# A change to a kernel

A Trainium2 kernel in raw Bass for eight cores. Each change is traced through the code before it is run; then its result is given, and at the end why.

## The inputs

From the reference program:

~~~python
D_MODEL = 1024
BATCH = 1
SEQ = 512
DEPTH = 1
CHUNK = 64
Q_BLOCK = 128
D_MIX = D_MODEL
DIFF_HEADS = 4
DIFF_QK_DIM = 64
DIFF_V_DIM = 2 * DIFF_QK_DIM
DIFF_WIDTH = DIFF_HEADS * DIFF_V_DIM
MLA_HEADS = 4
MLA_Q_RANK = 256
MLA_KV_RANK = 128
MLA_NOPE_DIM = 128
MLA_ROPE_DIM = 64
MLA_QK_DIM = MLA_NOPE_DIM + MLA_ROPE_DIM
MLA_V_DIM = 128
MLA_WIDTH = MLA_HEADS * MLA_V_DIM
ROPE_THETA = 10000.0
REL_BUCKETS = 32
REL_MAX_DIST = 128
RMS_EPS = 1e-6
NEG_INF = -1e30
COL_DIFF_Q = DIFF_HEADS * 2 * DIFF_QK_DIM
COL_DIFF_K = DIFF_HEADS * 2 * DIFF_QK_DIM
COL_DIFF_V = DIFF_WIDTH
COL_MLA_CQ = MLA_Q_RANK
COL_MLA_CKV = MLA_KV_RANK
COL_MLA_KR = MLA_ROPE_DIM
COL_GATE = D_MIX
IN_COLS = COL_DIFF_Q + COL_DIFF_K + COL_DIFF_V + COL_MLA_CQ + COL_MLA_CKV + COL_MLA_KR + COL_GATE
ML_HEADS = 4
ML_HEAD_DIM = 256
ML_W = ML_HEADS * ML_HEAD_DIM
ML_CHUNK = 64
SC_W = D_MODEL
CONV_K = 3
SB_HEADS = 16
SB_HEAD_DIM = 64
SB_W = SB_HEADS * SB_HEAD_DIM
SB_BLOCK = 128
N_BRANCH = 3
def setup_inputs(seed=0):
    out = dict(first_inputs(seed))
    for name, value in second_inputs(seed + 1).items():
        if name != "x":
            out[name + "_2"] = value
    return out
def setup_inputs(seed=0):
    import zlib
    import numpy as np
    out = dict(_drawn_inputs(seed))
    spreads = {}
    factors = {'ada_b': 3.335,
     'diff_q_norm': 8.0,
     'diff_k_norm': 6.876,
     'diff_lambda': 4.624,
     'diff_sub_norm': 2.951,
     'mla_q_a_norm': 8.0,
     'mla_kv_a_norm': 7.912,
     'mla_q_norm': 8.0,
     'mla_k_norm': 8.0,
     'ml_norm_g_2': 18.099,
     'norm_mlp_g_2': 9.589,
     'norm_final_g_2': 23.374}
    for name, (base, spread) in spreads.items():
        noise = np.random.default_rng([zlib.crc32(name.encode()), seed]).standard_normal(out[name].shape)
        drawn = base * np.exp(spread * noise) if base else spread * noise
        out[name] = __import__('jax').numpy.asarray(drawn.astype(out[name].dtype))
    for name, factor in factors.items():
        out[name] = (out[name] * factor).astype(out[name].dtype)
    return out
~~~

## The kernel

This version passes the check below. Parts that the changes do not touch are left out, as marked.

~~~python
import math
from contextlib import ExitStack
import numpy as np
import concourse.bass as bass
from concourse import mybir
F32 = mybir.dt.float32
F32R = mybir.dt.float32r
BF16 = mybir.dt.bfloat16
I32 = mybir.dt.int32
ALU = mybir.AluOpType
ACT = mybir.ActivationFunctionType
AX = mybir.AxisListType.X
P = 128
SEQ = 512
D = 1024
TT = SEQ // P
KT = D // P
HK = 4
CH = 512
N_CORES = 8
OWN = SEQ // N_CORES
OWN0 = SEQ - OWN
# ... lines 23 to 25 left out
SPLIT = 2
# ... lines 27 to 35 left out
N_BIAS, EARLY_BIAS, MID_BIAS = SEQ // 32, 5, 11
# ... lines 37 to 54 left out
def shape_constants():
# ... lines 56 to 59 left out
    for j, (_, b) in enumerate(STEPS):
# ... lines 61 to 72 left out
def core_constants(core):
    at = np.arange(SEQ)
# ... lines 75 to 80 left out
    return {
        "k_mask": mask.reshape(P, 2 * TT * OWN),
        "k_rows": np.broadcast_to(rows.reshape(1, 2 * SEQ), (MLH, 2 * SEQ)),
    }, np.tile(past[OWN0 - HALO:OWN0].astype(np.float32), P // HALO).reshape(P, 1)
def build_program(nc, A):
    ctx = ExitStack()
    with ctx:
        build(nc, A, ctx)
# ... lines 89 to 100 left out
def chunk_plan(A):
# ... lines 102 to 105 left out
    add("latent", A["w_in"], 1536, "T", "act", ncols=448)
    for i in range(3):
        add("qkv"[i], A["w_in"], CH * i, "T", "act")
    for i in range(2):
        add("gate", A["w_in"], 1984 + CH * i, "T", "act")
    for i in range(2):
        add("out1", A["w_out"], CH * i, "T", "dve", reverse=True, tiles=TT - 1)
    for i in range(2):
        add("sbk", A["w_in_2"], SB_COL + D + CH * i, "F", "act")
    for i in range(2):
        add("sbv", A["w_in_2"], SB_COL + 2 * D + CH * i, "T", "act")
    h, freed = 0, {"act": 0, "dve": 0}
    for c in plan:
        c["first"], h = h, h + c["halves"]
        c["end"] = h
# ... lines 121 to 127 left out
IF_COL = 4 * D
N_PIECES = 4
PIECE_K = KT // N_PIECES
def group_plan(A):
    w2 = A["w_in_2"]
# ... lines 133 to 136 left out
    groups = [wide("mlq", w2, ML_COL), wide("sbq", w2, SB_COL), wide("wkT", A["w_kT"], 0), wide("mlo", w2, ML_COL + 3 * D),
              wide("scc", w2, SC_COL + D), wide("scu", w2, SC_COL + 2 * D), wide("scb", w2, SC_COL)]
    groups += [wide("gsc", w2, GATE_COL + D), wide("gml", w2, GATE_COL), wide("gsb", w2, GATE_COL + 2 * D),
               wide("psc", A["w_sc_proj"], 0), wide("mlv", w2, ML_COL + 2 * D), wide("pml", A["w_ml_proj"], 0),
               wide("psb", A["w_sb_proj"], 0), wide("out2", A["w_out_2"], 0)]
    up = [wide(f"up{g}", A["w_up"], GRP * g) for g in range(4)]
    down = [wide(f"down{g}", A["w_down"], 0, GRP * g) for g in range(4)]
    return groups + [up[0], up[1], down[0], up[2], down[1], up[3], down[2], down[3]]
def build(nc, A, ctx):
    top = [(nc.sbuf_base + 31) // 32 * 32]
    def at(name, shape, dt=F32, offset=None):
        size = (int(np.prod(shape[1:])) * (2 if dt == BF16 else 4) + 31) // 32 * 32
        if offset is None:
            offset = top[0]
            top[0] += size
        assert offset + size <= nc.sbuf_usable_end, (name, offset, size)
        return nc.alloc_sbuf_tensor_at(name, shape, dt, offset=offset)
# ... lines 154 to 157 left out
            t = at(name, shape, dt, self.o)
            self.o += (int(np.prod(shape[1:])) * (2 if dt == BF16 else 4) + 31) // 32 * 32
            return t
    def sem(name):
        return ctx.enter_context(nc.semaphore(name))
    raw = [at(f"raw{i}", [P, HK * CH]) for i in range(RAW)]
    w_hi_at = top[0]
    w_hi = [at(f"w_hi{i}", [P, HK, CH], F32R) for i in range(SPLIT)]
    w_lo = [at(f"w_lo{i}", [P, HK, CH], F32R) for i in range(SPLIT)]
    cols = at("cols", [P, N_COLS + P + 8])
    ident, four = cols[:, N_COLS:N_COLS + P], cols[0:4, N_COLS + P:]
    tri = at("tri", [P, P], F32R)
    neg_ones = at("neg_ones", [P, P], F32R)
    ones = at("ones", [P, P])
    neg_half = at("neg_half", [P, 64])
    stat = at("stat", [P, 64])
    rstd = at("rstd", [P, 64])
    mod = at("mod", [P, 24])
    scale_cols = at("scale_cols", [P, 8])
    neg_lam = at("neg_lam", [P, 1])
    sub_cols = at("sub_cols", [P, 1])
    rstd_x = at("rstd_x", [P, TT])
# ... lines 180 to 186 stand in the diff
    X = at("residual", [P, TT, D])
    S1 = top[0]
    g1 = at("g1", [P, TT, D], F32, S0)
    r = Region(S0)
    wuq, wuk, wuv = r("wuq", [P, 2, 768]), r("wuk", [P, 512]), r("wuv", [P, 512])
    latT = r("latT", [P, 3, SEQ])
    r = Region(S1)
    cosb, sinb = r("cos", [P, TT, 32]), r("sin", [P, TT, 32])
    keys_at = r.o
    keys, lim_c = r("keys", [P, SEQ]), r("lim_c", [P, TT])
    pro = r.o
    dv, vm = r("dv", [P, TT, 512]), r("vm", [P, TT, 512])
    dq_at = r.o
    dq, dk = r("dq", [P, TT, 512]), r("dk", [P, TT, 512])
    mixed = at("mixed", [P, TT, D], F32, dq_at)
    qm_at = r.o
    qm, km = r("qm", [P, TT, 4, MQK]), r("km", [P, TT, 4, MQK])
    h1_at = r.o
    H1h, H1l = r("h1_hi", [P, KT, SEQ], F32R), r("h1_lo", [P, KT, SEQ], F32R)
    sq_m = at("sq_m", [P, 8, MQK], F32, r.o)
    latent = r("latent", [P, TT, 448])
    rt = [r(f"rt{i}", [P, TT, 32]) for i in range(4)]
# ... lines 209 to 211 left out
    places = r("places", [P, SEQ + P + TT], I32)
    keys_i, thr_i, pos_i = places[:, 0:SEQ], places[:, SEQ:SEQ + P], places[:, SEQ + P:]
    begin, later = r("early", [P, N_EARLY]), r("later", [P, N_LATER])
    lev, place, relb = begin[:, 0:P], begin[:, P:P + 4], begin[:, P + 4:]
    tri_in, lam_row, freq = later[:, 0:P], later[:, P:P + 256], later[:, P + 256:]
    d4 = r("d4", [P, 4])
    wb, wb_part = r("wb", [P, 2, 32]), r("wb_part", [P, 3, 2, 32], BF16)
    lim_i = r("lim_i", [P, P], I32)
    thr, lim = r("thr", [P, P]), r("lim", [P, P])
    steps = r("steps", [P, STEP_RING, SEQ], BF16)
    bias_out = r("bias_out", [P, BIAS_RING, SEQ])
    lam_t = r("lam_t", [P, 128])
    lim_ci = r("lim_ci", [P, TT], I32)
    pos_f = r("pos_f", [P, TT])
    ang, turns, turns2, red = (r(n, [P, TT * 32]) for n in ("ang", "turns", "turns2", "red"))
    sq_scr = r("sq_scr", [P, D])
    c_pad = r("c_pad", [P, 8, 32])
    mod_row = r("mod_row", [P, 2 * D])
    assert r.o <= h1_at
    tmp_n1 = at("tmp_n1", [P, 5, SEQ], F32, h1_at + 2 * KT * SEQ * 4)
    r = Region(qm_at)
    bias = r("bias", [P, 4, SEQ])
# ... lines 234 to 240 stand in the diff
    nmax, sums, rsum = r("nmax", [P, 4]), r("sums", [P, 4]), r("rsum", [P, 4])
    nmax2, sums2, rsum2 = r("nmax2", [P, 4]), r("sums2", [P, 4]), r("rsum2", [P, 4])
    mask, ATM, gate_sum = r("mask", [P, TT, SEQ]), r("ATM", [P, 2, 4, P]), r("gate_sum", [P, D])
    LM = [r(f"LM{i}", [P, SEQ]) for i in range(3)] + [at("LM3", [P, SEQ], F32, keys_at)]
    r = Region(qm_at)
    PAST = SEQ - P
    M1h, M1l = r("m1_hi", [P, KT, PAST], F32R), r("m1_lo", [P, KT, PAST], F32R)
    assert r.o <= h1_at
    sq2_at = r.o
    r = Region(S1)
    Hh, Hl = r("h_hi", [P, KT, SEQ], F32R), r("h_lo", [P, KT, SEQ], F32R)
    post = r.o
    r = Region(post)
    sbk, sbv = r("sbk", [P, KT, SEQ]), r("sbv", [P, TT, D])
    rows_at = r.o
    m1_own = at("m1_own", [P, KT, P], F32, rows_at)
    gif = r("gif", [36, SEQ])
    gf, gx, gF, gM = (r(n, [MLH, SEQ]) for n in ("gf", "gx", "gF", "gM"))
    rows = Region(rows_at)
    gates = [rows(f"sig_{n}", [P, CH]) for n in ("sc", "ml", "sb")]
    conv_at = rows.o
    sc_c, sc_zT = rows("sc_c", [P, CH]), rows("sc_zT", [P, CH])
    assert rows.o <= r.o
    sc_halo = at("sc_halo", [P, GRP * HALO // P], F32, conv_at)
    conv_a, conv_b = (at(f"conv_{n}", [P, KT, OWN], F32, conv_at + 2048 * i) for i, n in enumerate("ab"))
    gf_at = Region(rows_at + 4 * SEQ)
    m_diag, em, em2 = gf_at("m_diag", [MLH, MLH * OWN]), gf_at("em", [MLH, OWN]), gf_at("em2", [MLH, 2 * OWN])
    assert gf_at.o <= rows_at + 8 * SEQ
# ... lines 269 to 286 left out
    vrow = at("vrow", [MLH, 2, SEQ], F32, rows_at - 8 * SEQ)
    r1 = Region(qt_at)
    r1.o += 4 * D
    gate_row, otmp = r1("gate_row", [P, D]), r1("otmp", [P, 2, CH])
    diag = r1("diag", [P, TT, P])
    sq2 = at("sq2", [P, D], F32, sq2_at)
    assert sq2_at + 4 * D <= rows_at
# ... lines 294 to 298 left out
    u_ml, uT_ml = r("u_ml", [P, 2, D]), r("uT_ml", [P, KT, 2, P])
# ... lines 300 to 307 left out
    r = Region(w_hi_at)
# ... lines 309 to 320 left out
    bank = [psum[:, i, :] for i in range(8)]
    bias_d = nc.dram_tensor("bias_scratch", [16, P, SEQ], F32).ap()
    plan, groups = chunk_plan(A), group_plan(A)
    N_HALVES = plan[-1]["end"]
# ... lines 325 to 333 left out
    b_end = sum(c["halves"] for c in plan[:6])
    e_end = plan[7]["end"]
# ... lines 336 to 342 left out
    for h, count in zip(range(e_end + SPLIT, N_HALVES + SPLIT), (4, 4, 4, 4, 4, 8, 6, 2)):
# ... lines 344 to 348 left out
    fill_of = {f: n for n, f in enumerate(fills)}
    slot_buf, slot_from = list(raw), [0] * RAW
    def slots(name, offset, *from_pieces):
        count = len(from_pieces)
        for i, piece in enumerate(from_pieces):
# ... lines 354 to 356 left out
    W_LO = slots("w_lo", w_hi_at + 8192 * SPLIT, piece_at["mlv"], piece_at["mlv"] + 3)
# ... lines 358 to 364 left out
    W_HI = slots("w_hi", w_hi_at, piece_at["up1"] + 3, piece_at["down0"])
# ... lines 366 to 383 left out
    B = chunks("latent", "q", "k", "v", "gate", "gate")
# ... lines 385 to 387 left out
    for i, c in enumerate(plan):
        c["banks"] = [4 * (i % 2) + j for j in range(4)]
        c["prev"] = plan[i - 2] if i >= 2 else None
    for i, c in enumerate(KV):
# ... lines 392 to 406 left out
    late_loaded = sem("late_loaded")
    act_line, dve_line, pool_line = sem("act_line"), sem("dve_line"), sem("pool_line")
    MOD_BANKS = (0, 1, 4, 5)
    MOD_COLS_BANK = (0, 0, 4, 4)
    MIXED_ORDER, MIXED_BANK = (0, 1, 2, 4, 5, 6, 7, 3), (0, 1, 2, 5, 4, 5, 6, 7)
    H1_BANK = (4, 5, 6, 7, 6, 7, 5, 4)
    H_BANK = (4, 5, 6, 7, 0, 1, 2, 3)
    def bias_of(i):
        return (bias_first if i < 4 else bias)[:, i % 4, :]
    def bias_bank(m):
        return bank[2 + m % 2 if m < EARLY_BIAS else 6 + m % 2 if m < MID_BIAS else 3]
    N_IN = 3
    def by_pool(st):
        return st % 8 == 5
    def steps_before(m):
        pool = sum(by_pool(st) for st in range(BIAS_GROUPS * m))
        return BIAS_GROUPS * m - pool, pool
    block = ctx.enter_context(nc.Block())
    def bc(ap, n, w):
        return ap.rearrange("p (n o) -> p n o", o=1).broadcast_to([P, n, w])
    def col(name, i=0, n=1):
        return cols[:, COL[name] + i:COL[name] + i + n]
# ... lines 429 to 441 stand in the diff
            S[name] = sem(name)
        return S[name]
    own_norms = []
    @block.sync
    def _(sp):
        def load(dst, src, signal):
            sp.dma_start(dst, src).then_inc(signal, 16)
        load(places[:, :], A["places"], inputs_loaded)
        load(begin[:, :], A["early"], inputs_loaded)
        by_half = [(c, i) for c in plan for i in range(c["halves"])]
        for n, (what, a) in enumerate(fills):
            slot = fill_slot[n]
            early = what == "piece" and a < N_PIECES
            prev = fills[prev_fill[n]] if prev_fill[n] is not None else None
            first = prev is None or slot >= RAW and (prev[0] == "ada" or prev[0] == "piece" and prev[1] < N_PIECES)
            if not first:
                last_what, last_a = prev
                sp.wait_ge({"ada": ada_done, "half": lo_ready, "piece": pieces_used}[last_what], last_a + 1)
                if last_what == "half" and b_end <= last_a < e_end:
                    sp.wait_ge(s("own_out"), 1)
            elif early and slot not in H_END:
                sp.wait_ge(s("d_o"), 16)
# ... lines 464 to 489 left out
            if what == "ada":
                r0, c0 = HK * P * (ADA_ORDER[a] % 2), CH * (ADA_ORDER[a] // 2)
                w, src, k = CH, A["ada_w"][r0:r0 + HK * P, c0:c0 + CH].rearrange("(k p) n -> p k n", p=P), HK
# ... lines 493 to 501 left out
        for a in range(2):
            sp.dma_start(A["out"][:, CH * a:CH * a + CH], fin[OWN * a:OWN * a + OWN, :]).then_inc(s("out_stored"), 16)
# ... lines 504 to 506 left out
    def _(pool):
        line = Line(pool, pool_line)
        lo_n = [b_end]
        def lo_upto(n):
            while lo_n[0] < min(n, N_HALVES):
                h = lo_n[0]
                w = ncols_of[h]
                pool.wait_ge(hi_ready, h + 1)
                if h == B[-1]["end"]:
                    pool.wait_ge(s("d_max"), 8)
                pool.tensor_tensor(w_lo[h % SPLIT][:, :, 0:w],
                                   slot_buf[fill_slot[fill_of["half", h]]][:, 0:HK * w].rearrange("p (k n) -> p k n", k=HK),
                                   w_hi[h % SPLIT][:, :, 0:w].bitcast(F32), ALU.subtract).then_inc(lo_ready, 1)
                lo_n[0] += 1
# ... lines 521 to 526 left out
        pool.memset(neg_half[:, :], -0.5).then_inc(s("pool_set"), 1)
        pool.wait_ge(s("pool_set"), 1)
        pool.memset(ones[:, :], 1.0).then_inc(s("pool_set"), 1)
        pool.memset(c_pad[:, :, :], 0.0).then_inc(s("pool_set"), 1)
# ... lines 531 to 546 left out
        pool.wait_ge(half_done, B[-1]["end"])
        for t in range(TT):
            ins = pool.tensor_scalar(mask[:, t, :], keys[:, :], lim_c[:, t:t + 1], -NEG, ALU.is_ge, ALU.mult)
        ins.then_inc(s("pool_set"), 1)
        for a in range(N_SS, N_ADA):
            n = fill_of["ada", a]
            pool.wait_ge(*loaded(n))
            w = slot_buf[fill_slot[n]][:, :].rearrange("p (k n) -> p k n", k=HK)
            c0 = CH * ((a - N_SS) // 2)
            acc = gate_sum[:, c0:c0 + CH]
            for k in range(HK):
                line.mark(pool.tensor_scalar(w[:, k, :], w[:, k, :], c_act[:, HK * (a % 2) + k:HK * (a % 2) + k + 1],
                                             None, ALU.mult))
            line.settle()
            for k in range(HK):
                if a % 2 == 0 and k == 0:
                    continue
                in0 = w[:, 0, :] if a % 2 == 0 and k == 1 else acc
                last = pool.tensor_tensor(acc, in0, w[:, k, :], ALU.add)
                if k < HK - 1:
                    line.then(last)
            last.then_inc(ada_done, 1)
            pool.wait_ge(ada_done, a + 1)
        pool.wait_ge(s("gate_b_loaded"), 16)
        pool.tensor_tensor(gate_sum[0:1, :], gate_sum[0:1, :], gate_b[:, :], ALU.add).then_inc(s("pool_set"), 1)
        lo_upto(B[-1]["end"] + 2)
        for h in range(4):
            rsqrt(4, 4 * h)
        rsqrt(1, TT - 1)
        lo_upto(E[-1]["end"])
        rsqrt(1, 0)
        rsqrt(1, 1)
        lo_upto(E[-1]["end"] + 1)
        rsqrt(1, 2)
        lo_upto(N_HALVES)
        rsqrt(2)
        for _ in range(2):
            rsqrt(1)
            own_norms.append(rs[0])
    @block.tensor
    def _(pe):
        def gemm(c, xh, xl, ready=None, before_bank=None, bank_done=None):
            if c["prev"] is not None:
                pe.wait_ge(freed[c["prev"]["reader"]], c["prev"]["free_at"])
            kind, w = c["kind"], c["ncols"]
            for i in range(c["halves"]):
                h = c["first"] + i
                pe.wait_ge(lo_ready, h + 1)
                wh, wl = w_hi[h % SPLIT], w_lo[h % SPLIT]
                for j in range(c["tiles"] if kind == "T" else w // P):
                    out = bank[c["banks"][j]][:, 0:w] if kind == "T" else bank[c["banks"][j]][:, :]
                    if before_bank is not None:
                        before_bank(i, j)
                    for k in range(HK):
                        kk = (c["halves"] - 1 - i if c["reverse"] else i) * HK + k
                        if j == 0 and ready is not None:
                            pe.wait_ge(ready[0], ready[1] + kk + 1)
                        for a, (ww, xx) in enumerate(((wh, xh), (wh, xl), (wl, xh))):
                            if kind == "T":
                                lhs, rhs = xx[:, kk, j * P:(j + 1) * P], ww[:, k, 0:w]
                            else:
                                lhs, rhs = ww[:, k, j * P:(j + 1) * P], xx[:, kk, :]
                            last = pe.matmul(out, lhs, rhs, start=(i == 0 and k == 0 and a == 0),
                                             stop=(i == c["halves"] - 1 and k == HK - 1 and a == 2))
                    if bank_done is not None and i == c["halves"] - 1 and j < c["tiles"] - 1:
# ... lines 612 to 695 left out
        def latent_transposes():
            pe.wait_ge(freed["act"], B[0]["free_at"])
# ... lines 698 to 734 left out
        def beside_queries(i, j):
            if (i, j) == (0, 1):
                pe.wait_ge(freed["act"], B[0]["free_at"])
# ... lines 738 to 743 left out
        def beside_keys(i, j):
            if j == 2:
                latent_products(i, 1, B[1])
            elif (i, j) == (0, 3):
                pe.wait_ge(s("bias_evacuated"), N_BIAS)
        gemm(B[0], H1h, H1l, ready=(s("h1_lo"), 0), before_bank=beside_latents)
        gemm(B[1], H1h, H1l, before_bank=beside_queries)
        pe.wait_ge(s("latT_ready"), 3)
        gemm(B[2], H1h, H1l, before_bank=beside_keys)
        pe.wait_ge(s("lat_out"), 2)
        gemm(B[3], H1h, H1l, before_bank=lambda i, j: j == 2 and latent_products(2 + i, 0, B[2]))
        pe.wait_ge(s("lat_out"), 4)
        gemm(B[4], H1h, H1l)
        gemm(B[5], H1h, H1l)
        pe.wait_ge(freed["act"], B[4]["free_at"])
        def transposed_out(n):
            sem_, count = evacuated(n)
            pe.wait_ge(s(sem_), count)
        for f, (src, ready) in enumerate(((dq, 2), (dk, 3))):
            pe.wait_ge(s("normed"), ready)
            for n in range(4 * f, 4 * f + 4):
                transposed(src, n % 4, bank[TRD_BANK[n]]).then_inc(s("trd"), 1)
            pe.wait_ge(freed["act"], B[5]["free_at"])
        def latents_transposed(src, pe_src, n0):
            for f in range(6):
                n = n0 + f
                transposed_out(n - 6)
                for t in range(TT):
                    x = src[:, t, f, 0:P] if f < 4 else pe_src[:, t, P * (f - 4):P * (f - 3)]
                    last = pe.transpose(bank[TRD_BANK[n]][:, t * P:(t + 1) * P], x, ident[:, :])
                last.then_inc(s("trd"), 1)
        def diff_logits(i):
# ... lines 776 to 784 stand in the diff
                pe.wait_ge(s("m_max"), i - 1)
            pe.matmul(bank[4 + i % 2][:, :], qnT[:, h, t * P:(t + 1) * P], knT[:, h, :], start=True, stop=False)
            if i % 2:
                for j in (i - 1, i):
                    h, t = latent_item(j)
                    r0 = 64 * (h % 2)
                    pe.matmul(bank[4 + j % 2][:, :], qpT[r0:r0 + 64, h // 2, t * P:(t + 1) * P], kpT[r0:r0 + 64, h // 2, :],
                              start=False, stop=True).then_inc(s("m_qk"), 1)
        def weights_transposed(kind, j):
            out = item_bank(kind)
            pe.wait_ge(s("d_w" if kind == "d" else "m_exp"), j + 1)
            if j >= 1:
                pe.wait_ge(s(kind + "_o"), j)
            src = AM[:, j % 2, :] if kind == "d" else LM[j % 4][:, :]
            for kt in range(4):
                last = pe.transpose(out[:, kt * P:(kt + 1) * P], src[:, kt * P:(kt + 1) * P], ident[:, :])
            last.then_inc(s(kind + "_tr"), 1)
        def values_product(kind, j):
            pe.wait_ge(s(kind + "_at"), j + 1)
            h = j // 4 if kind == "d" else latent_item(j)[0]
            for kt in range(4):
                at_, v = ((AT, dv) if kind == "d" else (ATM, vm))
                last = pe.matmul(item_bank(kind)[:, 0:P], at_[:, j % 2, kt, :], v[:, kt, h * P:(h + 1) * P],
# ... lines 808 to 844 left out
        for a in range(2):
            if a == 1:
                pe.wait_ge(s("pool_set"), 5)
# ... lines 848 to 855 left out
            for n, k in enumerate(MIXED_ORDER[:-1]):
# ... lines 857 to 863 left out
        def own(k):
            return h_own[:, k, OWN0 - (SEQ - P):]
# ... lines 866 to 870 left out
        def own_product(name, x, b, start=True, stop=True, mid=None):
            for i in range(N_PIECES):
                own_piece(name, i, x, b, halves, start, stop)
                if mid is not None and i == 1:
# ... lines 875 to 880 left out
        def own_piece(name, i, x, b, moving=halves, start=True, stop=True, done=1):
            w = piece_of(name, i)
            for k in range(PIECE_K):
                for a, m in enumerate(moving(w, k)):
                    out = bank[b][OWN * a:OWN * a + OWN, :]
                    if moving is by_head:
# ... lines 887 to 938 left out
        def key_weights(h):
            w = piece_of("wkT", h)
            for j in range(2):
                for a, m in enumerate(halves(w, j)):
# ... lines 943 to 1040 left out
        for t in range(TT):
            n = 0
            for k in range(KT):
                for xx, qq in ((Hh, qth), (Hl, qth), (Hh, qtl)):
                    last = pe.matmul(bank[4 + t // 2][:, 256 * (t % 2):256 * (t % 2) + 256], xx[:, k, t * P:(t + 1) * P],
                                     qq[:, k, :], start=(n == 0 and t % 2 == 0), stop=(n == 3 * KT - 1),
# ... lines 1047 to 1224 left out
    def _(act):
        line = Line(act, act_line)
        def wait_chunk(c):
            act.wait_ge(half_done, c["end"])
        def weights_hi(h):
            w, fill = ncols_of[h], fill_of["half", h]
            act.wait_ge(*loaded(fill))
            if h >= SPLIT:
                act.wait_ge(half_done, h - SPLIT + 1)
            act.activation(w_hi[h % SPLIT][:, :, 0:w], slot_buf[fill_slot[fill]][:, 0:HK * w].rearrange("p (k n) -> p k n", k=HK),
                           ACT.Copy).then_inc(hi_ready, 1)
        def evac(c, j, dst, func=ACT.Copy, scale=1.0, src=None):
            b = bank[c["banks"][j]][:, 0:c["ncols"]] if src is None else src
# ... lines 1238 to 1241 left out
        def norm_hi(dst, done, hi_sem, scales, order=range(KT), banks=range(KT), own=None):
            for f in order:
                act.wait_ge(done[f // 4], f % 4 + 1)
                ins = act.activation(dst[:, f, 0:PAST], bank[banks[f]][:, 0:PAST], ACT.Copy, scale=scales(f))
                if own is not None:
# ... lines 1247 to 1254 left out
        act.dma_start(cols[:, :], A["cols"]).then_inc(inputs_loaded, 16)
        for t in range(TT):
            act.dma_start(X[:, t, :], A["x"][t * P:(t + 1) * P, :]).then_inc(s(f"tile_loaded{t}"), 16)
        act.dma_start(later[:, :], A["later"]).then_inc(s("later_loaded"), 16)
        act.wait_ge(inputs_loaded, 16 * N_IN)
        line.then(act.activation(c_act[:, :], col("c", 0, 8), ACT.Silu))
        act.wait_ge(s("pool_set"), 3)
# ... lines 1262 to 1300 left out
        act.dma_start(wuq[:, :, :], A["w_uq"].rearrange("(k p) n -> p k n", p=P)).then_inc(late_loaded, 16)
        act.dma_start(wuk[:, :], A["w_uk"]).then_inc(late_loaded, 16)
        act.dma_start(wuv[:, :], A["w_uv"]).then_inc(late_loaded, 16)
# ... lines 1304 to 1318 left out
        for c in B:
            if c["name"] == "gate" and c["end"] < b_end:
                weights_hi(c["end"])
            if c["name"] == "q":
                weights_hi(3)
                for m in range(MID_BIAS, N_BIAS):
                    if m == MID_BIAS + 4:
                        weights_hi(c["end"])
                    bias_rows(m)
                for i in range(BIAS_RING):
                    act.wait_ge(s(f"bias_stored{i}"), 16 * (N_BIAS // BIAS_RING))
                act.wait_ge(s("angles"), 1)
                act.activation(sinb[:, :, :], red[:, :].rearrange("p (t n) -> p t n", n=32), ACT.Sin)
                act.activation(cosb[:, :, :], ang[:, :].rearrange("p (t n) -> p t n", n=32), ACT.Sin).then_inc(s("angles"), 1)
                for f in range(3):
                    act.wait_ge(s("trl"), f + 1)
                    act.activation(latT[:, f, :], bank[f][:, :], ACT.Copy,
                                   scale=col("qa", f) if f < 2 else col("kva")).then_inc(s("latT_ready"), 1)
            elif c["name"] == "k":
                products_out(0, 1)
                weights_hi(c["end"])
                products_out(1, 1)
            elif c["name"] == "v":
                products_out(2, 0)
                weights_hi(c["end"])
                products_out(3, 0)
                act.wait_ge(s("ms_ready"), 4)
# ... lines 1346 to 1355 stand in the diff
                elif c["name"] == "latent":
                    evac(c, t, latent[:, t, :])
                else:
                    o = (c["col"] - 1984)
                    evac(c, t, g1[:, t, o:o + CH], func=ACT.Silu)
            if c is not B[0] and c["end"] + 1 < b_end:
                weights_hi(c["end"] + 1)
        for n in range(20):
            if n not in DVE_TRD:
                act.wait_ge(s("trd"), n + 1)
                act.activation(transposed_to[n], bank[TRD_BANK[n]][:, :], ACT.Copy, scale=transposed_gain[n]
                               ).then_inc(s("trd_by_act"), 1)
        act.wait_ge(s("lam"), 1)
        act.activation(lam[:, 2:4], lam[:, 0:2], ACT.Exp).then_inc(s("lam"), 1)
        def exps(kind, i):
            n_maps = 2 if kind == "d" else 1
            for c in range(n_maps):
                n = 2 * (i % 2) + c if kind == "d" else i % 4
                P_, m_, s_ = ((LP[:, i % 2, c, :], nmax, sums) if kind == "d" else (LM[i % 4][:, :], nmax2, sums2))
                act.wait_ge(s(kind + "_max"), n_maps * i + c + 1)
                act.activation(P_, P_, ACT.Exp, bias=m_[:, n:n + 1], scale=-1.0, accum_out=s_[:, n:n + 1]).then_inc(s(kind + "_exp"), 1)
        def weights_out(kind, j):
# ... lines 1378 to 1410 left out
        act.dma_start(X[:, TT - 1, :], A["x"][(TT - 1) * P:TT * P, :]).then_inc(s("x_own_again"), 16)
        act.dma_start(X[:, 0:TT - 1, :], A["x"][0:(TT - 1) * P, :].rearrange("(t p) d -> p t d", p=P)).then_inc(s("x_again"), 16)
# ... lines 1413 to 1431 left out
        act.dma_start(wif[:, :, :], A["w_in_2"][:, IF_COL:IF_COL + 8].rearrange("(k p) n -> p k n", p=P)
                      ).then_inc(s("late_consts"), 16)
        act.dma_start(own_mask[:, :, :, :].rearrange("p a t n -> p (a t n)"), A["k_mask"]).then_inc(s("late_consts"), 16)
        act.dma_start(fold[:, :], A["fold"]).then_inc(s("late_consts"), 16)
        act.dma_start(vrow[:, :, :].rearrange("h a n -> h (a n)"), A["k_rows"]).then_inc(s("late_consts"), 16)
# ... lines 1437 to 1482 left out
        act.dma_start(x_own[OWN:P, :], X[OWN:P, TT - 1, CH:D]).then_inc(s("x_own"), 16)
# ... lines 1484 to 1540 left out
        for a in range(2):
            act.dma_start(g_row[OWN * a:OWN * a + OWN, :], A["g_final"][:, CH * a:CH * a + CH].broadcast_to([OWN, CH])
# ... lines 1543 to 1561 left out
        for g in range(4):
            up_out(g)
            up_by_feature(g)
        own_squares(1)
        act.wait_ge(s("g_loaded"), 32)
    @block.vector
    def _(dve):
        line = Line(dve, dve_line)
        hi_n, lo_n = [b_end], [0]
        def lo_upto(n):
            while lo_n[0] < n:
                h = lo_n[0]
                w = ncols_of[h]
                dve.wait_ge(hi_ready, h + 1)
                dve.tensor_tensor(w_lo[h % SPLIT][:, :, 0:w],
                                  slot_buf[fill_slot[fill_of["half", h]]][:, 0:HK * w].rearrange("p (k n) -> p k n", k=HK),
                                  w_hi[h % SPLIT][:, :, 0:w].bitcast(F32), ALU.subtract).then_inc(lo_ready, 1)
                lo_n[0] += 1
        def hi_upto(n):
            while hi_n[0] < min(n, N_HALVES):
                h = hi_n[0]
                w = ncols_of[h]
# ... lines 1584 to 1591 stand in the diff
        def wait_chunk(c):
            hi_upto(c["end"] + SPLIT)
            dve.wait_ge(half_done, c["end"])
        rs = [0]
        def rsqrt():
            rs[0] += 1
            dve.wait_ge(s("rstd_ready"), rs[0])
        def norm_lo(dst, hi, hi_sem, lo_sem, scales, order=range(KT), banks=range(KT), n0=0):
            for n, f in enumerate(order):
                dve.wait_ge(hi_sem, n0 + n + 1)
                dve.scalar_tensor_tensor(dst[:, f, 0:PAST], bank[banks[f]][:, 0:PAST], scales(f), hi[:, f, 0:PAST].bitcast(F32),
                                         ALU.mult, ALU.subtract).then_inc(lo_sem, 1)
        def row_mean(t):
            dve.wait_ge(s("sq_row"), (t + 1) % TT + 1)
            dve.tensor_scalar(stat[:, t:t + 1], stat[:, t:t + 1], 1.0 / D, EPS, ALU.mult, ALU.add
                              ).then_inc(s("ms_ready"), 1)
        def row_diag(t):
            rsqrt()
            dve.tensor_scalar(diag[:, t, :], ident[:, :], rstd[:, t:t + 1], None, ALU.mult).then_inc(s("diag_ready"), 1)
        dve.wait_ge(inputs_loaded, 16 * N_IN)
        line.mark(dve.tensor_copy(keys[:, :], keys_i[:, :]))
        line.mark(dve.tensor_copy(thr[:, :], thr_i[:, :]))
        line.mark(dve.tensor_scalar(lim_i[:, :], thr_i[:, :], 63, None, ALU.bitwise_or))
        line.mark(dve.tensor_scalar(sub_cols[:, :], col("sub"), 1.0 - LAM_INIT, None, ALU.mult))
        for i, (gain, width) in enumerate((("dq", DQK), ("mqn", MQK), ("mqp", MQK))):
# ... lines 1617 to 1632 left out
        for part in range(3):
            ins = dve.tensor_copy(wb_part[:, part, :, :], wb[:, :, :])
            if part < 2:
                line.then(ins)
                line.then(dve.tensor_tensor(wb[:, :, :], wb[:, :, :], wb_part[:, part, :, :], ALU.subtract))
# ... lines 1638 to 1647 left out
        dve.tensor_scalar(stat[:, 0:4], stat[:, 0:4], 1.0 / D, EPS, ALU.mult, ALU.add).then_inc(s("ms_ready"), 1)
# ... lines 1649 to 1661 left out
        def feature_rows_lo(f):
# ... lines 1663 to 1667 left out
            dve.tensor_tensor(H1l[:, f, :], full, H1h[:, f, :].bitcast(F32), ALU.subtract).then_inc(s("h1_lo"), 1)
            if f % 2 == 0:
                dve.wait_ge(s("h1_lo"), f + 1)
        lo_upto(1)
# ... lines 1672 to 1675 left out
        lo_upto(2)
# ... lines 1677 to 1680 left out
        lo_upto(3)
        dve_steps(88, 104)
        lo_upto(4)
# ... lines 1684 to 1702 left out
        def rope(x1, x2):
# ... lines 1704 to 1708 left out
            line.mark(dve.tensor_tensor(x1, rt[0][:, :, :], rt[1][:, :, :], ALU.subtract))
            line.mark(dve.tensor_tensor(x2, rt[2][:, :, :], rt[3][:, :, :], ALU.add))
            line.settle()
        dve.wait_ge(freed["act"], B[0]["free_at"])
# ... lines 1713 to 1724 left out
        lo_upto(5)
# ... lines 1726 to 1737 left out
        for tn in (turns, turns2):
            line.then(dve.tensor_scalar(tn[:, :], tn[:, :], BIG, None, ALU.add))
            line.then(dve.tensor_scalar(tn[:, :], tn[:, :], BIG, None, ALU.subtract))
# ... lines 1741 to 1751 left out
        lo_upto(6)
# ... lines 1753 to 1755 left out
        dve.wait_ge(freed["act"], B[1]["free_at"])
# ... lines 1757 to 1759 left out
        lo_upto(7)
        rsqrt()
        dve.tensor_tensor(dq3, dq3, bc(rstd[:, 0:32], 32, DQK), ALU.mult).then_inc(s("normed"), 1)
        lo_upto(8)
        dve.wait_ge(freed["act"], B[2]["free_at"])
# ... lines 1765 to 1768 left out
        lo_upto(9)
        rsqrt()
        dve.tensor_tensor(dk3, dk3, bc(rstd[:, 32:64], 32, DQK), ALU.mult).then_inc(s("normed"), 1)
        lo_upto(10)
        dve.wait_ge(s("lat_out"), 4)
        for h in range(4):
            rope(qm[:, :, h, P:P + 32], qm[:, :, h, P + 32:MQK])
            line.mark(dve.tensor_copy(km[:, :, h, P:MQK], latent[:, :, 384:448]))
        line.settle()
        lo_upto(11)
        qm3, km3 = (x[:, :, :, :].rearrange("p t h e -> p (t h) e") for x in (qm, km))
        squares_of(qm3[:, 0:8, :], sq_m[:, :, :], 0)
        squares_of(qm3[:, 8:16, :], sq_m[:, :, :], 8)
        mean_squares(0, 16, MQK)
        lo_upto(12)
        squares_of(km3[:, 0:8, :], sq_m[:, :, :], 16)
        squares_of(km3[:, 8:16, :], sq_m[:, :, :], 24)
        mean_squares(16, 16, MQK)
        for x3, pe_, a in ((qm3, qpe, 0), (km3, kpe, 16)):
            rsqrt()
            line.mark(dve.tensor_tensor(pe_[:, :, :].rearrange("p t (h e) -> p (t h) e", e=MQK - P), x3[:, :, P:MQK],
                                        bc(rstd[:, a:a + 16], 16, MQK - P), ALU.mult))
            line.then(dve.tensor_tensor(x3[:, :, 0:P], x3[:, :, 0:P], bc(rstd[:, a:a + 16], 16, P), ALU.mult))
# ... lines 1792 to 1798 stand in the diff
        transposes_out(0, 14)
        def diff_maxima(i):
            dve.wait_ge(s(f"tile_loaded{i % 4}"), 16 * (i // 4 + 2))
            for c in range(2):
                dve.wait_ge(s("d_qk"), 2 * i + c + 1)
                n = 2 * (i % 2) + c
                dve.tensor_tensor_reduce(LP[:, i % 2, c, :], bank[n][:, :], bias_of(i), 1.0, -NEG, ALU.add, ALU.min,
                                         nmax[:, n:n + 1]).then_inc(s("d_max"), 1)
        def latent_maxima(i):
            if i == 0:
                dve.wait_ge(s("pool_set"), 4)
            dve.wait_ge(s("m_qk"), i + 1)
            if i >= 4:
                dve.wait_ge(s("m_tr"), i - 3)
            dve.tensor_tensor_reduce(LM[i % 4][:, :], bank[4 + i % 2][:, :], mask[:, latent_item(i)[1], :], 1.0, -NEG, ALU.add, ALU.min,
                                     nmax2[:, i % 4:i % 4 + 1]).then_inc(s("m_max"), 1)
        def diff_weights(j):
            if j == 0:
                dve.wait_ge(s("lam"), 2)
                line.then(dve.tensor_tensor(neg_lam[:, :], lam[:, 3:4], lam[:, 2:3], ALU.subtract))
                line.then(dve.tensor_scalar(neg_lam[:, :], neg_lam[:, :], LAM_INIT, None, ALU.subtract))
            n = 2 * (j % 2)
            dve.wait_ge(s("d_exp"), 2 * j + 2)
# ... lines 1822 to 1851 left out
                line.mark(latent_part(h))
            rsqrt()
            for t in range(TT):
                line.mark(dve.scalar_tensor_tensor(mixed[:, t, hs], mixed[:, t, hs], rstd[:, 4 * h + t:4 * h + t + 1],
                                                   g1[:, t, hs], ALU.mult, ALU.mult))
            line.settle()
            dve.engine_nop().then_inc(s("mixed_ready"), 1)
        def mixed_lo(a, b):
            norm_lo(M1l, M1h, s("m1_hi"), s("m1_lo"), lambda f: sub_cols[:, 0:1] if f < 4 else 1.0, MIXED_ORDER[a:b],
                    MIXED_BANK, a)
        diff_maxima(0)
        transposes_out(14, 20)
        for i in range(17):
            if 0 < i < 16:
                diff_maxima(i)
            if i >= 1:
                diff_weights(i - 1)
            if i >= 1:
                latent_maxima(i - 1)
            if i >= 2:
                latent_sum(i - 2)
            if i >= 7 and i % 4 == 3:
# ... lines 1874 to 1886 stand in the diff
            line.mark(dve.tensor_copy(gate_row[:, CH * i:CH * i + CH], bank[GATE_BANK[i]][:, :]))
        line.settle()
        dve.engine_nop().then_inc(s("gate_row"), 1)
        def residual_add(t, a, b):
            cs = slice(CH * a, CH * a + CH)
            o = (t + a) % 2 if t == TT - 1 else (t + 1) % 2
            line.then(dve.tensor_tensor(otmp[:, o, :], bank[b][:, :], gate_row[:, cs], ALU.mult))
            return dve.tensor_tensor(X[:, t, cs], X[:, t, cs], otmp[:, o, :], ALU.add)
        dve.wait_ge(s("own_out"), 1)
        dve.wait_ge(s("x_own_again"), 16)
        line.mark(residual_add(TT - 1, 0, 3))
        residual_add(TT - 1, 1, 7).then_inc(s("x_row"), 1)
        row_mean(TT - 1)
        row_diag(TT - 1)
        dve.memset(sbq[:, :, :], 0.0).then_inc(s("sbq_zero"), 1)
        line.mark(dve.memset(wifh[:, :, :].bitcast(F32), 0.0))
        line.mark(dve.memset(wifl[:, :, :].bitcast(F32), 0.0))
        line.settle()
        hi_upto(E[0]["end"] + 1)
        dve.wait_ge(half_done, E[0]["end"])
        dve.wait_ge(s("x_again"), 16)
        for t in range(TT - 1):
            ins = residual_add(t, 0, E[0]["banks"][t])
        ins.then_inc(freed["dve"], 1)
        hi_upto(E[1]["end"])
# ... lines 1912 to 1914 left out
        dve.tensor_tensor(Hl[:, :, PAST:], h_own[:, :, :], Hh[:, :, PAST:].bitcast(F32), ALU.subtract).then_inc(s("own_split"), 1)
        for t in range(TT - 1):
            dve.wait_ge(*((s("out1_rows"), t + 1) if t < TT - 2 else (half_done, E[1]["end"])))
            residual_add(t, 1, E[1]["banks"][t]).then_inc(s("x_row"), 1)
            if t == TT - 3:
# ... lines 1920 to 1923 left out
                hi_upto(E[1]["end"] + 1)
# ... lines 1925 to 1928 left out
        hi_upto(E[1]["end"] + SPLIT)
# ... lines 1930 to 1934 left out
        for a in range(2):
            ins = dve.tensor_tensor(wifl[:, :, 32 * a:32 * a + 4], wif[:, :, 4 * a:4 * a + 4],
                                    wifh[:, :, 32 * a:32 * a + 4].bitcast(F32), ALU.subtract)
        ins.then_inc(s("wif_ready"), 1)
        def key_weights_lo(h):
            dve.wait_ge(s("qt_hi"), h + 1)
            hs = slice(OWN * h, OWN * h + OWN)
            dve.tensor_tensor(by_feature(qtl[:, :, hs]), both_halves(TR[h % 2]), by_feature(qth[:, :, hs].bitcast(F32)),
                              ALU.subtract).then_inc(s("qt_lo"), 1)
# ... lines 1944 to 1949 left out
        hi_upto(KV[1]["first"] + 1)
# ... lines 1951 to 1953 left out
        line.then(dve.scalar_tensor_tensor(gf[:, :], gf[:, :], 0.0, gx[:, :], ALU.min, ALU.subtract))
# ... lines 1955 to 1957 left out
        line.then(dve.tensor_tensor(gif[0:MLH, :], gif[0:MLH, :], gF[:, :], ALU.subtract))
# ... lines 1959 to 1971 left out
        hi_upto(KV[1]["end"])
# ... lines 1973 to 1978 left out
        for t in range(TT):
            line.mark(dve.tensor_tensor(by_head(d_ml[:, t, :]), bc(gcol[:, MLH * t:MLH * t + MLH], MLH, OWN),
                                        by_head(cols_bank[:, 256:512]), ALU.subtract))
        line.settle()
        dve.tensor_scalar(d_ml[:, :, :], d_ml[:, :, :], 0.0, None, ALU.min).then_inc(s("ml_stages"), 1)
        hi_upto(KV[2]["end"])
# ... lines 1985 to 1996 left out
        hi_upto(KV[3]["first"] + 1)
# ... lines 1998 to 2009 left out
        hi_upto(N_HALVES)
# ... lines 2011 to 2062 left out
        def sb_softplus(u):
# ... lines 2064 to 2070 left out
            dve.tensor_tensor(tiles_of(u, sp_l), f, hi.bitcast(F32), ALU.subtract).then_inc(s("sp_split"), 1)
        def sb_weights(u):
            dve.wait_ge(s("sb_exp"), u + 1)
            for n, t in enumerate(SB_UNITS[u][1]):
# ... lines 2075 to 2129 left out
        def own_mean(n):
            dve.wait_ge(s("row_folded"), n + 1)
            dve.tensor_scalar(stat[:, 0:1], bank[TR[0]][:, 0:1], 1.0 / D, EPS, ALU.mult, ALU.add).then_inc(s("ms_ready"), 1)
# ... lines 2133 to 2149 left out
def kernel(x, c, positions, rel_bias, ada_w, ada_b, norm_g, w_in, diff_q_norm, diff_k_norm, diff_lambda,
# ... lines 2151 to 2167 left out
    shared = {
        "ada_w": f(ada_w)[0], "w_in": f(w_in)[0],
        "w_uq": f(w_uq)[0], "w_uk": f(w_uk)[0], "w_uv": f(w_uv)[0], "w_out": f(w_out)[0], "w_in_2": f(w_in_2)[0],
        "w_kT": f(w_in_2)[0][:, ML_COL + D:ML_COL + 2 * D].T,
        "w_ml_proj": f(w_ml_proj_2)[0], "w_sc_proj": f(w_sc_proj_2)[0], "w_sb_proj": f(w_sb_proj_2)[0],
        "w_out_2": f(w_out_2)[0], "w_up": f(w_up_2)[0], "w_down": f(w_down_2)[0],
        "g_final": f(norm_final_g_2).reshape(1, D), "gate_b": f(ada_b).reshape(1, 3 * D)[:, 2 * D:],
# ... lines 2175 to 2183 left out
    for core in range(N_CORES):
        order = (np.arange(SEQ) + OWN * (core + 1)) % SEQ
        pos = f(positions).reshape(SEQ)[order]
# ... lines 2187 to 2197 left out
        places = np.concatenate([np.broadcast_to(pos.reshape(1, SEQ), (P, SEQ)), np.repeat(pos.reshape(P, 4).T, P // 4, axis=0),
# ... lines 2199 to 2202 left out
    A = {n[3:]: nc.dram_tensor(n, a.shape, mybir.dt.from_np(a.dtype), kind="ExternalInput").ap()
         for n, a in in_maps[0].items()}
    A["out"] = nc.dram_tensor("out_x", (OWN, D), F32, kind="ExternalOutput").ap()
    build_program(nc, A)
    r = run_bass_kernel_spmd(nc, in_maps, core_ids=list(range(N_CORES)))
    return np.concatenate([r.results[core]["out_x"] for core in range(N_CORES)]).reshape(1, SEQ, D)
~~~

## The check

Each version is built for the chip and then run in the instruction-level simulator with its race detector on. The run must end, and the outputs must be finite and agree with the reference within bounds. A version can fail by a data race, a semaphore race, a deadlock, NaN or inf, wrong values, a read of memory that it has not written, or a refusal by the build. The simulator fills memory that was never written with NaN and refuses most reads of bytes that still belong to an earlier tile.

## Change 1, to the kernel above

~~~diff
--- before.py
+++ after.py
@@ -180,7 +180,7 @@
     c_act = at("c_act", [P, 8])
     lam = at("lam", [P, 4])
     q_gain = at("q_gain", [P, 3])
-    gate_b = at("gate_b", [1, D], F32, w_hi_at)
+    gate_b = at("gate_b", [1, D], F32, w_hi_at + 8192 * (2 * SPLIT - 1))
     pe_at = top[0]
     qpe, kpe = at("qpe", [P, TT, 256]), at("kpe", [P, TT, 256])
     S0 = top[0]
@@ -234,7 +234,8 @@
     LP, AM, AT = r("LP", [P, 2, 2, SEQ]), r("AM", [P, 2, SEQ]), r("AT", [P, 2, 4, P])
     bias_first = at("bias_first", [P, 4, SEQ], F32, w_hi_at + 8192 * SPLIT)
     r = Region(h1_at)
-    qT, kT = r("qT", [P, 4, SEQ]), r("kT", [P, 4, SEQ])
+    qT, kT = r("qT", [P, 4, SEQ], F32R), r("kT", [P, 4, SEQ], F32R)
+    qTl, kTl = (at(n, [P, 4, SEQ], F32R, w_hi_at + 8192 * i) for i, n in enumerate(("qT_lo", "kT_lo")))
     qnT, knT = r("qnT", [P, 4, SEQ]), r("knT", [P, 4, SEQ])
     qpT, kpT = r("qpT", [P, 2, SEQ]), r("kpT", [P, 2, SEQ])
     sq_o = r("sq_o", [P, TT, P])
@@ -429,13 +430,14 @@
     transposed_to = ([qT[:, f, :] for f in range(4)] + [kT[:, f, :] for f in range(4)]
                      + [qnT[:, f, :] for f in range(4)] + [qpT[:, f, :] for f in range(2)]
                      + [knT[:, f, :] for f in range(4)] + [kpT[:, f, :] for f in range(2)])
+    transposed_lo = [qTl[:, f, :] for f in range(4)] + [kTl[:, f, :] for f in range(4)]
     transposed_gain = ([q_gain[:, 0:1]] * 4 + [col("dk")] * 4 + [q_gain[:, 1:2]] * 4 + [q_gain[:, 2:3]] * 2 + [col("mkn")] * 4
                        + [col("mkp")] * 2)
     TRD_BANK = (*range(8), *range(2, 8), *range(2, 8))
-    DVE_TRD = (0, 1, 2, 4, 6, 8, 10, 12, 16, 18)
+    N_SPLIT_TRD, DVE_TRD = 8, (8, 10, 12, 16, 18)
     def evacuated(n):
-        mine = n in DVE_TRD
-        return "trd_by_dve" if mine else "trd_by_act", sum((m in DVE_TRD) == mine for m in range(n + 1))
+        mine = n < N_SPLIT_TRD or n in DVE_TRD
+        return "trd_by_dve" if mine else "trd_by_act", sum(m < N_SPLIT_TRD or (m in DVE_TRD) == mine for m in range(n + 1))
     S = {}
     def s(name):
         if name not in S:
@@ -776,9 +778,12 @@
             h, t = divmod(i, 4)
             if i >= 2:
                 pe.wait_ge(s("d_max"), 2 * (i - 1))
-            for c in range(2):
-                pe.matmul(bank[2 * (i % 2) + c][:, :], qT[64 * c:64 * c + 64, h, t * P:(t + 1) * P],
-                          kT[64 * c:64 * c + 64, h, :], start=True, stop=True).then_inc(s("d_qk"), 1)
+            for a, (qq, kk) in enumerate(((qT, kT), (qT, kTl), (qTl, kT))):
+                for c in range(2):
+                    last = pe.matmul(bank[2 * (i % 2) + c][:, :], qq[64 * c:64 * c + 64, h, t * P:(t + 1) * P],
+                                     kk[64 * c:64 * c + 64, h, :], start=(a == 0), stop=(a == 2))
+                    if a == 2:
+                        last.then_inc(s("d_qk"), 1)
         def latent_logits(i):
             h, t = latent_item(i)
             if i >= 2:
@@ -1346,10 +1351,11 @@
             if c is B[-1]:
                 act.wait_ge(half_done, c["end"] - 1)
                 act.wait_ge(lo_ready, c["end"])
-                act.dma_start(gate_b[:, :], A["gate_b"]).then_inc(s("gate_b_loaded"), 16)
                 for i in range(4):
                     load_bias(i)
             wait_chunk(c)
+            if c is B[-1]:
+                act.dma_start(gate_b[:, :], A["gate_b"]).then_inc(s("gate_b_loaded"), 16)
             for t in range(4):
                 if c["name"] in "qkv":
                     evac(c, t, {"q": dq, "k": dk, "v": dv}[c["name"]][:, t, :])
@@ -1584,8 +1590,6 @@
                 fill = fill_of["half", h]
                 dve.wait_ge(*loaded(fill))
                 dve.wait_ge(half_done, h - SPLIT + 1)
-                if h == B[-1]["end"]:
-                    dve.wait_ge(s("pool_set"), 5)
                 dve.tensor_copy(w_hi[h % SPLIT][:, :, 0:w],
                                 slot_buf[fill_slot[fill]][:, 0:HK * w].rearrange("p (k n) -> p k n", k=HK)).then_inc(hi_ready, 1)
                 hi_n[0] += 1
@@ -1792,7 +1796,11 @@
             dve.engine_nop().then_inc(s("normed"), 1)
         def transposes_out(a, b):
             for n in range(a, b):
-                if n in DVE_TRD:
+                if n < N_SPLIT_TRD:
+                    dve.wait_ge(s("trd_by_act"), n + 1)
+                    dve.scalar_tensor_tensor(transposed_lo[n], bank[TRD_BANK[n]][:, :], transposed_gain[n],
+                                             transposed_to[n].bitcast(F32), ALU.mult, ALU.subtract).then_inc(s("trd_by_dve"), 1)
+                elif n in DVE_TRD:
                     dve.wait_ge(s("trd"), n + 1)
                     dve.tensor_scalar(transposed_to[n], bank[TRD_BANK[n]][:, :], transposed_gain[n], None, ALU.mult
                                       ).then_inc(s("trd_by_dve"), 1)
@@ -1874,13 +1882,12 @@
                 head_squares(i // 4 - 1)
             if i in HEAD_GATED_AT:
                 head_gated(HEAD_GATED_AT.index(i))
-            if i in (9, 10):
-                hi_upto(B[-1]["end"] + i - 8)
         latent_sum(15)
         dve.wait_ge(s("m_o"), 16)
         for h in (2, 3):
             latent_part(h).then_inc(s("mixed_ready"), 1)
         head_gated(3)
+        hi_upto(B[-1]["end"] + SPLIT)
         mixed_lo(KT - 1, KT)
         dve.wait_ge(s("gate_mm"), 1)
         for i in range(2):
~~~

### Trace

**Step 1. The hunks in order.**
- H1: `gate_b` moves from `w_hi_at` to `w_hi_at + 8192 * 3`, which is `w_lo[1]`.
- H2: `qT`, `kT` become F32R. New `qTl`, `kTl` lie at `w_hi_at` and `w_hi_at + 8192`.
- H3: new list `transposed_lo`; `DVE_TRD` shrinks; `evacuated` recounts `trd_by_act` and `trd_by_dve`.
- H4: `diff_logits` issues three products per map into banks `2 * (i % 2) + c`; `d_qk` is raised on the third.
- H5: the `gate_b` DMA moves behind `wait_chunk(c)`.
- H6: the `pool_set` wait in `hi_upto` goes.
- H7: `transposes_out` writes low parts for n < 8 after `trd_by_act`.
- H8: the `hi_upto` calls at i = 9 and 10 go; one `hi_upto(B[-1]["end"] + SPLIT)` stands after `head_gated(3)`.

**Step 2. H1 and H5: does `gate_b` overlap live data?** A split tile is HK * CH * 4 = 8192 bytes, so `w_lo[1]` spans +24576 to +32767. `bias_first` is 4 * 512 * 4 = 8192 bytes at +16384, exactly `w_lo[0]`, so the two are disjoint. The plan gives `latent`, `q`, `k`, `v` and two `gate` chunks. Each row-weight chunk has KT / HK = 2 halves, so `B[-1]["end"]` is 12, which agrees with the twelve halves that `lo_upto(12)` makes on VectorE. Half 11 is the last to use `w_lo[1]` in B, and `wait_chunk` waits `half_done` for 12. The DMA therefore follows the last read. Pool adds `gate_b` behind `gate_b_loaded` 16, and its own write of half 13 into `w_lo[1]` comes later in its program, which alone is no wait on that add. Against the reads in B the placement holds.

**Step 3. H2: who owns `w_hi` while `qTl` and `kTl` live there?** Each is 4 * 512 * 4 = 8192 bytes and fills one `w_hi` tile. VectorE writes n = 0 after `trd_by_act` >= 1, which follows `trd` 1. PE issues that transpose after `gemm(B[5], ...)`, and the Trainium skill's TensorE page says that matmuls start and complete in program order. Hence halves 10 and 11 have been read. The next writer of `w_hi` is `hi_upto` for half 12. In its new place it follows `diff_maxima(15)`, which waits `d_qk` 2 * 15 + 1 + 1 = 32, so every low product has been read. That also covers the `pool_set` wait removed in H6: `gate_b` no longer lies in `w_hi`.

**Step 4. H3 and H7: do the counts agree?** ScalarE evacuates every n outside (8, 10, 12, 16, 18), so n = 0..7 raise `trd_by_act` to 1..8, and VectorE waits n + 1. VectorE then raises `trd_by_dve` to n + 1.
- `evacuated(2)`: mine is true, the sum over m = 0..2 is 3, as VectorE counts.
- `evacuated(8)`: `trd_by_dve`, 9.
- `evacuated(9)`: not mine; the eight n < 8 count, 8 fails, 9 counts, giving 9. ScalarE's ninth increment is n = 9.
- `evacuated(19)`: 8 plus 9, 11, 13, 14, 15, 17, 19 gives 15, ScalarE's total.

On one bank VectorE reads only after ScalarE has finished, and PE reuses bank 2 at n = 8 after `trd_by_dve` 3. No two engines meet on a bank.

**Step 5. H7 and H4: are the operands legal?** The new `scalar_tensor_tensor` has one PSUM input, one SBUF input and a [P, 1] gain, all starting at partition 0; the output is SBUF. That keeps the rule of one PSUM tensor input and the quadrant rule. `transposed_to[n].bitcast(F32)` reads what ScalarE wrote, behind its semaphore. In `diff_logits` both operands of every product are F32R, on rows 64c..64c+63. The products alternate between c = 0 and c = 1, but these go to different banks, for i = 0 banks 0 and 1. Each has `start` only at a = 0, and since the banks differ, neither clears the other's bits. `d_qk` still gets two increments per item, 2i + 1 and 2i + 2. The lines waiting before the first logits are left out; the counts above give no contradiction.

**Step 6. H8: who needs the halves that `hi_upto` used to make at i = 9 and 10?** ScalarE's `weights_hi` serves halves below `b_end` = 12: the loop calls `c["end"] + 1` only when it is below `b_end`. VectorE starts with `hi_n = [b_end]`, so `hi_ready` 13 and 14 come from `hi_upto`. The old calls were `hi_upto(13)` at i = 9 and `hi_upto(14)` at i = 10.

The consumer is Pool. After the gate sums its program reads:
`lo_upto(B[-1]["end"] + 2)`
`for h in range(4): rsqrt(4, 4 * h)`.
With `lo_n = [b_end]`, the first trip has h = 12 and runs `pool.wait_ge(hi_ready, 13)`; the second has h = 13 and waits `hi_ready` 14. Only then does Pool reach `rsqrt(4, 0)` of this loop. Pool's queue is in order, so nothing behind the wait can run.

**Step 7. Does VectorE need that `rsqrt` before its new `hi_upto`?** The visible part of `head_gated` calls `rsqrt()`, which does `rs[0] += 1` and `dve.wait_ge(s("rstd_ready"), rs[0])`. It then uses `rstd[:, 4 * h + t:...]`, the four columns that Pool's `rsqrt(4, 4 * h)` names. The body of Pool's `rsqrt` is left out; its call list matches VectorE's waits one for one from here through row 2: four heads, then `TT - 1`, then rows 0, 1 and 2.

VectorE's order after the change is `head_gated(0..2)` inside the loop at `HEAD_GATED_AT`, then `latent_sum(15)`, `m_o` 16, `latent_part`, `head_gated(3)`, then `hi_upto(14)`. The values of `HEAD_GATED_AT` are left out, but all four calls precede the new `hi_upto`.

Trip by hand: VectorE reaches `head_gated(0)` and waits for the `rstd_ready` increment of Pool's `rsqrt(4, 0)`. Pool stands at `wait_ge(hi_ready, 13)`. The thirteenth increment is the `tensor_copy` in `hi_upto`, which VectorE issues only after `head_gated(3)`. Each waits for the other.

**Step 8. Can anything else break the cycle?** `wait_chunk` on VectorE also calls `hi_upto`, but no printed line before `head_gated` uses it for a chunk in this range. A call there would also write `w_hi[0]` under live `qTl`. ScalarE's printed `hi_ready` increments stop at half 11. An earlier surplus of `rstd_ready` would need one Pool `rsqrt` per VectorE wait to fail in the passing code's pairing, and even `head_gated(3)` alone takes the fourth of the group. The cycle depends on no timing.

**Step 9. Weighing.** Placement, counts, bank order and operand rules of the split logits hold as far as the printed lines go. The moved `hi_upto` protects `kTl`, yet Pool still makes the low halves 12 and 13 ahead of the head statistics. VectorE waits for those statistics before making the high halves. The forecast is a deadlock at `head_gated(0)`, met on every schedule.

Verdict before the run: it deadlocks (chance of passing: 4 in 100).

### Result

The version deadlocked.

~~~text
DeadlockException: Deadlock detected!
simulate(): machine quiescent with 14 timeline(s) still parked — deadlock:
  Core 0: DVE waits for PL, PL waits for DVE.
  Core 0: DVE is stuck at I-5718 (TensorScalarPtr, kernel.py:1863): rstd_ready (Sem155) is 6 and must be >= 7. PL I-623 (TensorTensor, kernel.py:527) would add 1, but comes 3 instructions after I-618, where PL is stuck; 10 more instructions would add to it.
  Core 0: PL is stuck at I-618 (EventSemaphore, just before kernel.py:519): hi_ready (Sem124) is 12 and must be >= 13. DVE I-5856 (TensorCopy, kernel.py:1593) would add 1, but comes 94 instructions after I-5718, where DVE is stuck; 11 more instructions would add to it.
  Core 0: ACT is stuck at I-4667 (Activation
~~~

## Trying a fix

Step 7 found it: DVE lacks `rstd_ready` 7 (has 6), PL lacks `hi_ready` 13 (has 12). The message is cut at ACT. Repair: Pool's four `rsqrt(4, 4 * h)` must precede `lo_upto(B[-1]["end"] + 2)`; moving VectorE's call back would overwrite live `qTl`.

~~~diff
--- before.py
+++ after.py
@@ -572,7 +572,7 @@
         pool.wait_ge(s("gate_b_loaded"), 16)
         pool.tensor_tensor(gate_sum[0:1, :], gate_sum[0:1, :], gate_b[:, :], ALU.add).then_inc(s("pool_set"), 1)
-        lo_upto(B[-1]["end"] + 2)
         for h in range(4):
             rsqrt(4, 4 * h)
+        lo_upto(B[-1]["end"] + 2)
         rsqrt(1, TT - 1)
         lo_upto(E[-1]["end"])
~~~

Pool now serves all four head statistics before it waits for `hi_ready` 13 and 14, and VectorE raises those right after `head_gated(3)`. The order and counts of `rsqrt` and of the low halves stay the same. `rsqrt(1, TT - 1)` still follows both halves. The risk is a left-out TensorE wait for `lo_ready` 13 ahead of work that head 3 needs, or a race that the deadlock hid. Chance of passing: 85 in 100.

The patched version passed the check.

The run confirms that no wait cycle or race is left in the simulator; the patched version was not run on a chip. The patch cures the fault and takes no line of the change back. It gives up making low halves 12 and 13 ahead of the head statistics on Pool, an overlap that the late `hi_upto` had already ruled out. The forecast's risk of a left-out TensorE wait did not come true.

## Why change 1 failed

The rule, from code and message: two in-order queues deadlock when each stands at a wait whose only remaining increments come on the other queue, behind the wait where that one stands. The same Pool order stood in the first kernel. There the `hi_upto` calls at i = 9 and 10 fed it, so `head_gated(0)` must have come after i = 10. A chip would hang too; the Trainium skill's page on hangs lists unsatisfiable semaphore waits.

The trace in hindsight. Steps 6 and 7 decided it, and both hold.

The result settles step 7's open points. `rstd_ready` 7 of 17 (6, the one that the named instruction adds, and 10 more) is the first head's, since Pool's printed calls from `rsqrt(4, 0)` on number 11. So the stop is at `head_gated(0)`, and no hidden VectorE or ScalarE line supplied half 12. That also closes step 8's doubts about `wait_chunk` and a surplus of `rstd_ready`.

Step 7 leaned on Pool's unprinted `rsqrt` body and on `HEAD_GATED_AT`. Step 4's "No two engines meet on a bank" and step 5's waits before the first logits rest partly on left-out lines; the patched version keeps that code and passed.

To carry over. When a producer's step moves later on one in-order queue, list what it now follows there. Check that the consumer's queue does not supply any of those waits from behind its own wait for that producer.
